# A change to a kernel

A Trainium2 kernel in Tile for eight cores. Each change is traced through the code before it is run; then its result is given, and at the end why.

## The inputs

From the reference program:

~~~python
D_MODEL = 1024
BATCH = 1
SEQ = 1024
DEPTH = 1
D_ATT = D_MODEL // 2
D_SSM = D_MODEL - D_ATT
HEAD_DIM = 64
ATT_HEADS = D_ATT // HEAD_DIM
ATT_KV_HEADS = 2
GQA = ATT_HEADS // ATT_KV_HEADS
KV_DIM = ATT_KV_HEADS * HEAD_DIM
L_CMP = 32
CMP_STRIDE = 16
L_SLC = 64
TOP_N = 8
WIN = 256
QBLK = 128
FORCE_SCORE = 1.0e4
NEG_INF = -1.0e30
SSM_HEAD_DIM = 64
SSM_HEADS = D_SSM // SSM_HEAD_DIM
SSM_GROUPS = 2
HEADS_PER_GROUP = SSM_HEADS // SSM_GROUPS
D_STATE = 128
CONV_W = 4
SSD_CHUNK = 128
D_CONV = D_SSM + 2 * SSM_GROUPS * D_STATE
N_EGROUPS = 4
EXPERTS_PER_GROUP = 4
N_EXPERTS = N_EGROUPS * EXPERTS_PER_GROUP
TOP_K_INNER = 2
D_EXPERT = 256
SPLIT_SIZES = (D_ATT, KV_DIM, KV_DIM, KV_DIM, KV_DIM, KV_DIM, KV_DIM, ATT_HEADS * 3, D_SSM, D_CONV, SSM_HEADS)
D_IN = sum(SPLIT_SIZES)
EPS = 1e-6
kernel_name = "nsa_ssd_hymba_hiermoe_trunk"
~~~

The reference program's inputs, by name, type and shape, before any split over the cores:

~~~text
x: bfloat16 [1, 1024, 1024]
attn_norm_w: bfloat16 [1, 1024]
w_in: bfloat16 [1, 1024, 2848]
q_norm_w: bfloat16 [1, 64]
k_norm_w: bfloat16 [1, 3, 64]
cmp_pe: bfloat16 [1, 2, 32, 64]
cmp_w1: bfloat16 [1, 2, 2048, 64]
cmp_w2: bfloat16 [1, 2, 64, 64]
attn_out_norm_w: bfloat16 [1, 512]
conv_w: bfloat16 [1, 4, 1024]
conv_b: bfloat16 [1, 1024]
dt_bias: bfloat16 [1, 8]
A_log: bfloat16 [1, 8]
D_skip: bfloat16 [1, 8]
ssm_norm_w: bfloat16 [1, 512]
w_out: bfloat16 [1, 1024, 1024]
ffn_norm_w: bfloat16 [1, 1024]
router_g_w: bfloat16 [1, 1024, 4]
router_g_b: bfloat16 [1, 4]
router_e_w: bfloat16 [1, 1024, 16]
router_e_b: bfloat16 [1, 16]
w_gate: bfloat16 [1, 16, 1024, 256]
w_up: bfloat16 [1, 16, 1024, 256]
w_down: bfloat16 [1, 16, 256, 1024]
~~~

## The kernel

This version passes the check below. Parts that the changes do not touch are left out, as marked.

~~~python
import numpy as np
from concourse import mybir
import concourse.bass as bass
F32 = mybir.dt.float32
BF = mybir.dt.bfloat16
H = mybir.dt.float16
AF = mybir.ActivationFunctionType
ALU = mybir.AluOpType
AX = mybir.AxisListType
GROUPS = [list(range(8))]
EPS = 1e-6
NEG = -60000.0
def input_shard_spec():
    ax = ("core_a", "core_b", "hbm")
    return {
        "w_gate": (None, ax, None, None),
        "w_up": (None, ax, None, None),
        "w_down": (None, ax, None, None),
    }
def _tables():
    slopes = np.exp2(-8.0 * (np.arange(8) + 1) / 8).astype(np.float32)
    p = np.arange(128)
# ... lines 23 to 62 left out
    st[:, 256:768] = np.tile(Mc.T, (1, 4))
    st[:, 768:896] = Wm
    st[:, 896:1408] = np.tile(Wm.T, (1, 4))
# ... lines 66 to 72 left out
def kernel(tc, ins, outs):
    nc = tc.nc
    V, S, G, T, SP = nc.vector, nc.scalar, nc.gpsimd, nc.tensor, nc.sync
# ... lines 76 to 80 left out
    with es:
        P0 = es.enter_context(tc.tile_pool(name="p0", bufs=1))
        pw = es.enter_context(tc.tile_pool(name="pw", bufs=2, space=bass.MemoryType.PSUM))
        pt = es.enter_context(tc.tile_pool(name="pt", bufs=1, space=bass.MemoryType.PSUM))
        pm = es.enter_context(tc.tile_pool(name="pm", bufs=1, space=bass.MemoryType.PSUM))
        px = es.enter_context(tc.tile_pool(name="px", bufs=2, space=bass.MemoryType.PSUM))
        po = es.enter_context(tc.tile_pool(name="po", bufs=2, space=bass.MemoryType.PSUM))
        es2 = es.enter_context(ExitStack())
        P1 = es2.enter_context(tc.tile_pool(name="p1", bufs=1))
        SC = es2.enter_context(tc.tile_pool(name="sc", bufs=2))
        es3 = ExitStack()
        PA = es3.enter_context(tc.tile_pool(name="pa", bufs=1, side="right"))
        cur = [P1]
        def sb(shape, dt, name, pool=None):
            return (pool or cur[0]).tile(shape, dt, name=name)
        def psw():
            return pw.tile([128, 512], F32, name="psw", tag="w")
        def pst():
            return pt.tile([128, 1024], H, name="pst", tag="t")
        def psm():
            return pm.tile([128, 512], F32, name="psm", tag="m")
        def psmt():
            return pm.tile([128, 1024], H, name="psmt", tag="m")
        def psx():
            return px.tile([128, 512], F32, name="psx", tag="x")
        def psxt():
            return px.tile([128, 1024], H, name="psxt", tag="x")
        def pso():
            return po.tile([128, 512], F32, name="pso", tag="o")
        def mm(out, l, r, start, stop, skip=False):
            return T.matmul(out, l, r, start=start, stop=stop, skip_group_check=skip)
# ... lines 112 to 123 left out
        W = sb([128, 8, 2848], BF, "W", PA)
# ... lines 125 to 140 left out
        QA = [sb([128, 4, 128], H, f"QA{g}") for g in range(2)]
        QAw = [sb([128, 4, 128], H, f"QAw{g}") for g in range(2)]
        mnd = [sb([128, 8, 105], H, f"mnd{i}") for i in range(2)]
# ... lines 144 to 172 left out
        KW = sb([128, 10, 514], H, "KW")
        G.memset(KW[:, 0:2, :], 0.0)
        ident = st[:, 0:128]
        Mc, McT, Wm, WmT = st[:, 128:256], st[:, 256:768], st[:, 768:896], st[:, 896:1408]
        tri, iota1 = stf[:, 0:128], stf[:, 264:392]
# ... lines 178 to 181 left out
        ones = sb([128, 128], F32, "ones", P0)
        V.memset(ones[:], 1.0)
        rs_n = [0]
        def rstd(ssq, n, rows, cols):
            rs_n[0] += 1
            t = sb([rows, cols], F32, f"rs{rs_n[0]}")
            V.tensor_scalar(t[:], ssq, 1.0 / n, EPS, ALU.mult, ALU.add)
            r = sb([rows, cols], F32, f"rr{rs_n[0]}")
            G.tensor_tensor(r[:], t[:], mhalf[0:rows, 0:cols], ALU.pow)
            return r
        def acc(ka, tile_ap):
            return (
                lambda g: ka[:, g, :],
                lambda g: tile_ap[:, g * 128:(g + 1) * 128],
                lambda g: tile_ap[:, 256 + g * 65:321 + g * 65],
                lambda g: tile_ap[:, 386 + g * 64:450 + g * 64],
            )
        mallw = sb([128, 8], F32, "mallw")
        malls = sb([128, 8], F32, "malls")
        m3 = sb([128, 8, 3], F32, "m3")
        def wm(h):
            g, hh = h // 4, h % 4
            ps = psx()
            mm(ps[:, 0:256], QAw[g][:, hh, :], KAw[:, 0:2, g, :], True, False, True)
            mm(ps[:, 256:384], QAw[g][:, hh, :], KAw[:, 2, g, :], False, False, True)
            mm(ps[:, 0:128], ident, Wm, False, False, True)
            mm(ps[:, 256:384], ident, Mc, False, True, True)
            V.tensor_reduce(mallw[:, h:h + 1], ps[:, 0:384], AX.X, ALU.max)
        def sel_units(g):
            def own():
                ps = psx()
                for hh in range(4):
                    mm(ps[:, hh * 128:(hh + 1) * 128], QA[g][:, hh, :], KAo[:, g, :], hh == 0, False, True)
                    mm(ps[:, hh * 128:(hh + 1) * 128], ident, Mc, False, hh == 3, True)
                V.tensor_reduce(m3[:, 4 * g:4 * g + 4, 2], ps[:].rearrange("p (h t) -> p h t", h=4), AX.X, ALU.max)
            def unit(hh, hf):
                ps = psx()
                mm(ps[:], QA[g][:, hh, :], KAs[:, 4 * hf:4 * hf + 4, g, :], True, True)
                V.tensor_reduce(m3[:, 4 * g + hh, hf:hf + 1], ps[:], AX.X, ALU.max)
            return [own] + [lambda hh=hh, hf=hf: unit(hh, hf) for hh in range(4) for hf in range(2)]
        def sel_max_done(g):
            V.tensor_reduce(malls[:, 4 * g:4 * g + 4], m3[:, 4 * g:4 * g + 4, :], AX.X, ALU.max)
        def put_max(Qa, mall, md, g):
            V.tensor_scalar(md[:, 4 * g:4 * g + 4, 96], mall[:, 4 * g:4 * g + 4], -1.0, None, ALU.mult)
            mf = md[:].rearrange("p h s -> p (h s)")
            ps = pst()
            for hh in range(4):
                h = 4 * g + hh
                T.transpose(ps[0:104, hh * 128:(hh + 1) * 128], mf[:, h * 104:h * 104 + 104], ident)
            S.copy(Qa[g][96:104], ps[96:104, 0:512].rearrange("p (h t) -> p h t", h=4))
        def steps(Qa, slots, mask_k, g):
            O = []
            pTs = {}
            def score(si):
                ka, kb = slots[si][0:2]
                p2 = psw()
                mk = mask_k.get(si)
                mm(p2[:], ka(g), Qa[g][:], True, False)
                mm(p2[:], kb(g), QB[:, 4 * g:4 * g + 4, :], False, mk is None)
                if mk is not None:
                    mm(p2[:], ident, mk, False, True)
                pTs[si] = SC.tile([128, 4, 128], H, name="pT", tag="pT", bufs=4)
                S.activation(pTs[si][:].rearrange("p h t -> p (h t)"), p2[:], AF.Exp)
            def value(si):
                if si == 0:
                    O.append(pso())
                vv, vl = slots[si][2:4]
                for hh in range(4):
                    mm(O[0][:, hh * 65:hh * 65 + 65], pTs[si][:, hh, :], vv(g), si == 0 and hh == 0, False, True)
                    mm(O[0][:, hh * 65:hh * 65 + 64], pTs[si][:, hh, :], vl(g), False, si == len(slots) - 1 and hh == 3, True)
            n = len(slots)
            out = [lambda: score(0)]
            for si in range(n):
                if si + 1 < n:
                    out.append(lambda si=si: score(si + 1))
                out.append(lambda si=si: value(si))
            def norm(nm, gi, first=False):
                cf = sb([128, 4], F32, f"cf{nm}{g}")
                ov = O[0][:, 0:260].rearrange("p (h e) -> p h e", e=65)
                V.reciprocal(cf[:], ov[:, :, 64])
                V.tensor_tensor(cf[:], cf[:], gt[:, 4 * g:4 * g + 4, gi], ALU.mult)
                tmp = SC.tile([128, 4, 64], F32, name="otmp", tag="otmp")
                if first:
                    return V.tensor_tensor(oat[:, 4 * g:4 * g + 4, :], ov[:, :, 0:64], cf[:].unsqueeze(2).to_broadcast([128, 4, 64]), ALU.mult)
                V.tensor_tensor(tmp[:], ov[:, :, 0:64], cf[:].unsqueeze(2).to_broadcast([128, 4, 64]), ALU.mult)
                V.tensor_add(oat[:, 4 * g:4 * g + 4, :], oat[:, 4 * g:4 * g + 4, :], tmp[:])
            return out, norm
        def merge(a, b):
            i = j = 0
            while i < len(a) or j < len(b):
                if j >= len(b) or (i < len(a) and i * len(b) <= j * len(a)):
                    a[i]()
                    i += 1
                else:
                    b[j]()
                    j += 1
        with tc.manual_schedule(engines={mybir.EngineType.PE, mybir.EngineType.DVE, mybir.EngineType.Activation, mybir.EngineType.Pool}):
# ... lines 279 to 283 left out
            uT = sb([128, 2, 8, 148], H, "uT", PA)
            def n1(xin, rows, nm):
                sq = SC.tile([128, 1024], BF, name="sq", tag="big")
                ss = sb([rows, 1], F32, "ss" + nm)
                S.activation(sq[0:rows, :], xin, AF.Square, accum_out=ss[:])
                u = SC.tile([128, 1024], F32, name="u32", tag="big2")
                V.tensor_tensor(u[0:rows, :], xin, nw[0:rows, :], ALU.mult)
                return u, rstd(ss[:], 1024, rows, 1)
            def n2h(u, r, rows):
                uh = SC.tile([128, 1024], H, name="uh", tag="uh")
                S.activation(uh[0:rows, :], u[0:rows, :], AF.Copy, scale=r[:, 0:1])
                return uh
            def n2l(u, r, rows, uh):
                ul = SC.tile([128, 1024], H, name="ul", tag="ul")
                V.scalar_tensor_tensor(ul[0:rows, :], u[0:rows, :], r[:, 0:1], uh[0:rows, :], ALU.mult, ALU.subtract)
                return ul
            def uT_own(i, t):
                ps = psxt()
                for k in range(8):
                    T.transpose(ps[:, k * 128:(k + 1) * 128], t[:, k * 128:(k + 1) * 128], ident)
                (V.tensor_copy if i == 0 else S.copy)(uT[:, i, :, 3:131], ps[:].rearrange("p (k t) -> p k t", k=8))
            def uT_halo(i, t):
                ps = psxt()
                for k in range(8):
                    T.transpose(ps[:, k * 20:k * 20 + 19], t[0:19, k * 128:(k + 1) * 128], ident[0:19, 0:19])
                pv = ps[:, 0:160].rearrange("p (k t) -> p k t", k=8)
                V.tensor_copy(uT[:, i, :, 0:3], pv[:, :, 0:3])
                V.tensor_copy(uT[:, i, :, 131:147], pv[:, :, 3:19])
# ... lines 312 to 329 left out
            sqk = SC.tile([128, 512], F32, name="sqk", tag="big")
# ... lines 331 to 333 left out
            kn = SC.tile([128, 4, 64], F32, name="kn", tag="kn")
            V.tensor_tensor(kn[:].rearrange("p (s g) d -> p s g d", s=2), kv4[:, :, 0:2, :], qkw[:, 128:256].rearrange("p (s d) -> p s d", s=2).unsqueeze(2).to_broadcast([128, 2, 2, 64]), ALU.mult)
            rk = rstd(ss[:, 8:12], 64, 128, 4)
            pp = px.tile([128, 1024], BF, name="ppe", tag="x")
# ... lines 338 to 350 left out
            def kcbuild(kv):
                for g in range(2):
                    for hf in range(2):
                        src = kc32[kv][:, g, 16 * hf:16 * hf + 128].rearrange("p (n l) -> p l n", l=16)
                        dh = kcb[kv][:, 16 * hf:16 * hf + 16, 8 * g:8 * g + 8]
                        (S.copy if kv else V.tensor_copy)(dh, src)
                        V.tensor_sub(kcb[kv][:, 16 * hf:16 * hf + 16, 16 + 8 * g:24 + 8 * g], src, dh)
# ... lines 358 to 360 left out
            def qmm(i):
                for k in range(8):
                    mm(psq[:], uT[:, i, k, 3:131], W[:, k, 0:512], k == 0 and i == 0, k == 7 and i == 1)
            qmm(0)
            knw = SC.tile([128, 4, 64], F32, name="knw", tag="kn")
# ... lines 366 to 371 left out
            for kv in range(2):
                ps2 = psx()
                for l in range(32):
                    mm(ps2[0:64, 0:33], w1[:, kv, l, :], kcb[kv][:, l, :], l == 0, l == 31)
                hps.append(ps2)
            qmm(1)
            def hfin(kv):
# ... lines 379 to 381 left out
                hx = sb([64, 16], F32, f"hx{kv}")
                V.scalar_tensor_tensor(hx[:], hp[:, 0:16], hp[:, 32:33], hp[:, 16:32], ALU.add, ALU.add)
                th = sb([64, 16], F32, f"th{kv}")
                S.activation(th[:], hx[:], AF.Tanh, scale=0.5)
                V.scalar_tensor_tensor(th[:], th[:], 1.0, hx[:], ALU.add, ALU.mult)
                h2 = sb([64, 2, 16], H, f"h2{kv}")
                V.tensor_scalar(h2[:, 0, :], th[:], 0.5, None, ALU.mult)
# ... lines 389 to 395 left out
            for j in range(4):
                T.transpose(psT[:, j * 128:(j + 1) * 128], ksrc[:, j].rearrange("p a d -> p (a d)"), ident)
            for s, pay in ((1, payw), (0, pays)):
                V.tensor_copy(pay[:, 0:256], psT[:, s * 256:(s + 1) * 256])
# ... lines 400 to 403 left out
            KS = sb([128, 8, 514], H, "KS")
            def ag_k(dst, pay, stm):
                with tc.collective(replica_groups=GROUPS, shared_outs=[dst], sems=1, stream=stm) as cc:
                    inc = cc.remote_dma_broadcast_einops(dst, pay[:], remote_sem=cc.sems[0], repeat="R p f -> S p R f")
                    cc.wait_inc(cc.sems[0], inc, acquire=[dst])
            ag_k(KW[:, 2:10, :], payw, "kw")
            KL = sb([128, 2, 514], H, "KL")
            SP.dma_start(out=KL[:], in_=KW[:, bass.ds(pid, 2), :])
            psc = psx()
            for kv in range(2):
                for g in range(2):
                    for i in range(2):
                        lo = kv * 128 + g * 64
                        mm(psc[0:8, lo:lo + 64], hid[kv][:, i, 8 * g:8 * g + 8], w2[:, kv, :], lo == 0 and i == 0, lo == 192 and i == 1, True)
            ck = sb([8, 256], F32, "ck")
            S.copy(ck[:], psc[0:8, 0:256])
            csq = sb([8, 128], F32, "csq")
            V.tensor_mul(csq[:], ck[:, 0:128], ck[:, 0:128])
            css = sb([8, 2], F32, "css")
            V.tensor_reduce(css[:], csq[:].rearrange("p (g d) -> p g d", g=2), AX.X, ALU.add)
            cr = rstd(css[:], 64, 8, 2)
            psg = psm()
            for k in range(8):
                for i in range(2):
                    mm(psg[:, 0:24], uT[:, i, k, 3:131], W[:, k, 1280:1304], k == 0 and i == 0, False, True)
                    mm(psg[:, 24:32], uT[:, i, k, 3:131], W[:, k, 2840:2848], False, k == 7 and i == 1, True)
            sqq = SC.tile([128, 512], F32, name="sqq", tag="big")
            S.activation(sqq[:, 0:512], psq[:], AF.Square)
            V.tensor_reduce(ss[:, 0:8], sqq[:, 0:512].rearrange("p (h d) -> p h d", h=8), AX.X, ALU.add)
            qw8 = sb([128, 64], F32, "qw8")
            V.tensor_scalar(qw8[:], qkw[:, 0:64], 0.125, None, ALU.mult)
            rq = rstd(ss[:, 0:8], 64, 128, 8)
            qn = SC.tile([128, 8, 64], F32, name="qn", tag="qn")
            V.tensor_tensor(qn[:], psq[:].rearrange("p (h d) -> p h d", h=8), qw8[:].unsqueeze(1).to_broadcast([128, 8, 64]), ALU.mult)
            gt = sb([128, 8, 3], F32, "gt")
            S.activation(gt[:], psg[:, 0:24].rearrange("p (h c) -> p h c", h=8), AF.Tanh, scale=0.5)
            V.tensor_scalar(gt[:], gt[:], 0.5, 0.5, ALU.mult, ALU.add)
            dtr = sb([128, 8], F32, "dtr")
            V.tensor_tensor(dtr[:], psg[:, 24:32], sv[:, 0:8], ALU.add)
            xa = sb([128, 8, 128], F32, "xa")
            xc = sb([128, 8, 131], F32, "xc")
            def xbc(grp):
                ps = psw()
                first, last = True, grp[-1]
                for a, ii in enumerate(grp):
                    for k in range(8):
                        for i in range(2):
                            mm(ps[:, a * 131:(a + 1) * 131], W[:, k, 1816 + 128 * ii:1944 + 128 * ii], uT[:, i, k, 0:131], first, ii == last and k == 7 and i == 1, True)
                            first = False
                S.copy(xc[:, grp[0]:last + 1, :], ps[:, 0:131 * len(grp)].rearrange("p (a t) -> p a t", t=131))
            def conv_v(grp):
                V.tensor_scalar(xc[:, grp[0]:grp[-1] + 1, 0:3], xc[:, grp[0]:grp[-1] + 1, 0:3], tab[:, 56:57], None, ALU.mult)
                for ii in grp:
                    S.activation(xa[:, ii, :], xc[:, ii, 0:128], AF.Identity, bias=cw[:, 4, ii:ii + 1], scale=cw[:, 0, ii:ii + 1])
                for j in range(1, 4):
                    for ii in grp:
                        V.scalar_tensor_tensor(xa[:, ii, :], xc[:, ii, j:j + 128], cw[:, j, ii:ii + 1], xa[:, ii, :], ALU.mult, ALU.add)
            def conv_g(lo):
                V.tensor_scalar(xc[:, lo:lo + 2, 0:3], xc[:, lo:lo + 2, 0:3], tab[:, 56:57], None, ALU.mult)
                ctmp = SC.tile([128, 2, 128], F32, name="ctmp", tag="ctmp", bufs=1)
                for j in range(4):
                    wj = cw[:, j, lo:lo + 2].unsqueeze(2).to_broadcast([128, 2, 128])
                    G.tensor_tensor((ctmp if j else xa[:, lo:lo + 2])[:], xc[:, lo:lo + 2, j:j + 128], wj, ALU.mult)
                    G.tensor_tensor(xa[:, lo:lo + 2], xa[:, lo:lo + 2], cw[:, 4, lo:lo + 2].unsqueeze(2).to_broadcast([128, 2, 128]) if j == 0 else ctmp[:], ALU.add)
            xbc((0, 1, 2))
            ckn = sb([8, 2, 64], F32, "ckn")
# ... lines 470 to 479 left out
            for i in range(6):
                T.transpose(ps[:, i * 8:i * 8 + 8], csrc[:, i].rearrange("p g d -> p (g d)"), ident[0:8, 0:8])
            pc = sb([128, 48], H, "pc")
            V.tensor_copy(pc[:], ps[:, 0:48])
# ... lines 484 to 487 left out
            qnw = SC.tile([128, 8, 64], F32, name="qnw", tag="qn")
# ... lines 489 to 492 left out
            pp = pm.tile([128, 1024], BF, name="pcw", tag="m")
            T.transpose(pp[:, 0:40], cw_r[:], identb[0:40, 0:40])
            cw = sb([128, 5, 8], F32, "cw")
            V.tensor_scalar(cw[:], pp[:, 0:40].rearrange("p (j i) -> p j i", j=5), 0.5, None, ALU.mult)
            dt = sb([128, 8], F32, "dt")
            S.activation(dt[:], dtr[:], AF.Softplus)
            An = sb([128, 8], F32, "An")
            S.activation(An[:], sv[:, 8:16], AF.Exp)
            G.tensor_copy(KAo[0:64], pays[0:64, 0:256].rearrange("p (g t) -> p g t", g=2))
            G.tensor_copy(KAw[0:64, 2], payw[0:64, 0:256].rearrange("p (g t) -> p g t", g=2))
# ... lines 503 to 515 left out
            xbc((3, 4, 5))
            conv_v((0, 1, 2))
            conv_g(4)
            QB = sb([128, 8, 128], H, "QB")
            ps = pst()
            for h in range(8):
                T.transpose(ps[:, h * 128:(h + 1) * 128], qsrc[:, h].rearrange("p a d -> p (a d)"), ident)
            pv = ps[:].rearrange("p (h t) -> p h t", h=8)
            S.copy(QB[:], pv)
            for hf in range(2):
                G.tensor_copy(KAs[0:64, 4 * hf:4 * hf + 4], KS[0:64, 4 * hf:4 * hf + 4, 0:256].rearrange("p s (g t) -> p s g t", g=2))
            for g in range(2):
                V.tensor_copy(QAw[g][0:64], QB[64:128, 4 * g:4 * g + 4])
            kcv = kcg[:].rearrange("p r (a n) -> p r a n", a=6)
            psS = psx()
            for h in range(8):
                g = h // 4
                mm(psS[:, h * 64:(h + 1) * 64], QB[:, h, :], kcv[:, :, g, :], h == 0, False, True)
                mm(psS[:, h * 64:(h + 1) * 64], QB[:, h, :], kcv[:, :, 2 + g, :], False, False, True)
            mm(psS[:], ident, tabh[:], False, True, True)
            wslots = [acc(KAw[:, 0], KL[:, 0, :]), acc(KAw[:, 1], KL[:, 1, :]), acc(KAw[:, 2], payw[:])]
            sslots = [acc(KAs[:, r], KS[:, r, :]) for r in range(8)] + [acc(KAo, pays)]
            w0, wn0 = steps(QAw, wslots, {0: WmT, 2: McT}, 0)
            w1_, wn1 = steps(QAw, wslots, {0: WmT, 2: McT}, 1)
            sc3 = psS[:].rearrange("p (h n) -> p h n", h=8)
            mc = sb([128, 8], F32, "mc")
            V.tensor_reduce(mc[:], sc3, AX.X, ALU.max)
            V.tensor_scalar(mc[:], mc[:], -30000.0, None, ALU.max)
            sc2 = SC.tile([128, 8, 64], F32, name="sc2", tag="sc")
            V.tensor_tensor(sc2[:], sc3, mc[:].unsqueeze(2).to_broadcast([128, 8, 64]), ALU.subtract)
            ec = SC.tile([128, 8, 64], F32, name="ec", tag="ec")
            S.activation(ec[:], sc2[:], AF.Exp)
            xbc((6, 7))
            for g in range(2):
                S.copy(QA[g][0:64], QB[64:128, 4 * g:4 * g + 4])
            conv_g(6)
            pdm = pso()
            def dummy(n):
                for i in range(n):
                    mm(pdm[:], wrm[:, 0:128], wrm[:], True, True)
            dummy(4)
            wm(0)
            dummy(4)
            sm = sb([128, 8], F32, "sm")
            V.tensor_reduce(sm[:], ec[:], AX.X, ALU.add)
            V.tensor_scalar(sm[:], sm[:], 1e-30, None, ALU.max)
            V.reciprocal(sm[:], sm[:])
            pcm = SC.tile([128, 8, 64], F32, name="pcm", tag="ec")
            V.tensor_tensor(pcm[:], ec[:], sm[:].unsqueeze(2).to_broadcast([128, 8, 64]), ALU.mult)
            wm(1)
            dummy(6)
            pch = sb([128, 8, 64], H, "pch")
            S.copy(pch[:], pcm[:])
            imp = sb([128, 2, 64], F32, "imp")
            V.tensor_reduce(imp[:], pcm[:].rearrange("p (g h) n -> p g n h", g=2), AX.X, ALU.add)
            i4 = imp[:].rearrange("p g (j a) -> p g j a", a=4)
            sco = sb([128, 2, 16], F32, "sco")
            V.tensor_reduce(sco[:], i4, AX.X, ALU.add)
            V.scalar_tensor_tensor(sco[:], i4[:, :, :, 3], -0.5, sco[:], ALU.mult, ALU.add)
            V.scalar_tensor_tensor(sco[:, :, 1:16], i4[:, :, 0:15, 3], 0.5, sco[:, :, 1:16], ALU.mult, ALU.add)
            V.tensor_tensor(sco[:], sco[:], tab[:, 0:16].unsqueeze(1).to_broadcast([128, 2, 16]), ALU.mult)
            V.tensor_tensor(sco[:], sco[:], tab[:, 16:32].unsqueeze(1).to_broadcast([128, 2, 16]), ALU.add)
            mx8 = sb([128, 2, 8], F32, "mx8")
            bsrc = sb([128, 2, 80], H, "bsrc")
            V.memset(bsrc[:], 0.0)
            slm = sb([128, 2, 16], F32, "slm")
            for g in range(2):
                V.max(mx8[:, g, :], sco[:, g, :])
                V.scalar_tensor_tensor(slm[:, g, :], sco[:, g, :], mx8[:, g, 7:8], tab[:, 32:48], ALU.is_ge, ALU.mult)
            V.tensor_scalar(bsrc[:, :, 64:80], slm[:], -NEG, NEG, ALU.mult, ALU.add)
            conv_v((3,))
            a = sb([128, 8], F32, "a")
            V.scalar_tensor_tensor(a[:], dt[:], -1.0, An[:], ALU.mult, ALU.mult)
            psa = psm()
            mm(psa[:, 0:8], tri, a[:], True, False, True)
            mm(psa[:, 8:16], ones[:], a[:], False, True, True)
            acs = sb([128, 16], F32, "acs")
            V.tensor_copy(acs[:], psa[:, 0:16])
            nacs = sb([128, 8], F32, "nacs")
            V.tensor_scalar(nacs[:], acs[:, 0:8], -1.0, None, ALU.mult)
            dec = sb([128, 8], F32, "dec")
            V.tensor_sub(dec[:], acs[:, 8:16], acs[:, 0:8])
            S.activation(dec[:], dec[:], AF.Exp)
            ein = sb([128, 8], F32, "ein")
            S.activation(ein[:], acs[:, 0:8], AF.Exp)
            zs = sb([128, 512], F32, "zs")
            psz = psm()
            def zmm(k):
                for i in range(2):
                    mm(psz[:], uT[:, i, k, 3:131], W[:, k, 1304:1816], k == 0 and i == 0, k == 7 and i == 1)
            def z_fin():
                S.activation(zs[:], psz[:], AF.Tanh, scale=0.5)
                V.scalar_tensor_tensor(zs[:], zs[:], 1.0, psz[:], ALU.add, ALU.mult)
            wm(2)
            for k in range(4):
                zmm(k)
            wm(3)
            for k in range(4, 8):
                zmm(k)
            psb = pst()
            for g in range(2):
                T.transpose(psb[0:80, g * 128:(g + 1) * 128], bsrc[:, g, :], ident)
            for g in range(2):
                V.tensor_copy(QA[g][64:80], psb[64:80, g * 128:(g + 1) * 128].unsqueeze(1).to_broadcast([16, 4, 128]))
            put_max(QAw, mallw, mnd[0], 0)
            xb = sb([128, 8, 128], H, "xb")
            xbl = sb([128, 4, 128], H, "xbl")
            def x_act():
                xth = SC.tile([128, 1024], F32, name="xth", tag="big2")
                xaf = xa[:].rearrange("p i t -> p (i t)")
                S.activation(xth[:], xaf, AF.Tanh)
                xl = SC.tile([128, 1024], F32, name="xl", tag="big2")
                V.scalar_tensor_tensor(xl[:], xth[:], 1.0, xaf, ALU.add, ALU.mult)
                S.copy(xb[:].rearrange("p i t -> p (i t)"), xl[:])
                G.tensor_sub(xbl[:].rearrange("p i t -> p (i t)"), xl[:, 0:512], xb[:, 0:4].rearrange("p i t -> p (i t)"))
            oat = sb([128, 8, 64], F32, "oat")
            vcs = sb([128, 2, 8, 8], H, "vcs")
            vcm = sb([64, 2, 128], H, "vcm")
            pcT = sb([64, 8, 128], H, "pcT")
            def vc_t():
                ps = pst()
                for i in range(2):
                    V.tensor_copy(vcs[:, i], kcv[:, :, 4 + i, :])
                    T.transpose(ps[0:64, i * 128:(i + 1) * 128], vcs[:, i].rearrange("p r n -> p (r n)"), ident)
                V.tensor_copy(vcm[:], ps[0:64, 0:256].rearrange("p (i d) -> p i d", i=2))
            def pc_t():
                ps = pst()
                for h in range(8):
                    T.transpose(ps[0:64, h * 128:(h + 1) * 128], pch[:, h, :], ident)
                S.copy(pcT[:], ps[0:64].rearrange("p (h t) -> p h t", h=8))
            u0, u1 = sel_units(0), sel_units(1)
            es3.close()
            PL = es.enter_context(tc.tile_pool(name="pl", bufs=1, side="right", reuse_waits="tile"))
            wo = sb([128, 8, 1024], BF, "wo", PL)
            SP.dma_start(out=wo[:], in_=ins["w_out"][0].rearrange("(k p) n -> p k n", p=128))
            Lm = sb([128, 8, 128], H, "Lm", PL)
            GT = sb([128, 2, 128], F32, "GT", PL)
            psy_ = []
            def d_cb():
                pcb = psm()
                for g in range(2):
                    mm(pcb[:, g * 128:(g + 1) * 128], xb[:, 4 + g, :], xb[:, 6 + g, :], g == 0, g == 1, True)
                S.copy(GT[:].rearrange("p g t -> p (g t)"), pcb[:, 0:256])
            def d_seg(g):
                ps = psm()
                for hh in range(4):
                    h = 4 * g + hh
                    mm(ps[:, hh * 128:(hh + 1) * 128], a[:, h:h + 1].to_broadcast([128, 128]), tri, hh == 0, False, True)
                mm(ps[:], ident, McT, False, True, True)
                sg = SC.tile([128, 4, 128], F32, name="sg", tag="uh")
                for hh in range(4):
                    S.activation(sg[:, hh, :], ps[:, hh * 128:(hh + 1) * 128], AF.Exp, bias=nacs[:, 4 * g + hh:4 * g + hh + 1])
                V.tensor_tensor(Lm[:, 4 * g:4 * g + 4, :], sg[:], GT[:, g, :].unsqueeze(1).to_broadcast([128, 4, 128]), ALU.mult)
            def d_y():
                psy = psm()
                psy_.append(psy)
                for h in range(8):
                    mm(psy[:, h * 64:(h + 1) * 64], Lm[:, h, :], Xh[:, h, :], h == 0, h == 7, True)
# ... lines 674 to 678 left out
            Xd = sb([128, 8, 64], H, "Xd", PL)
            stp = sb([128, 8, 33], mybir.dt.int32, "stp", PL)
            stg = sb([128, 8, 33], mybir.dt.int32, "stg", PL)
            ys = sb([128, 8, 64], F32, "ys", PL)
            sing = sb([128, 8, 64], H, "sing", PL)
            def xs_hi():
                ps = psmt()
                for ii in range(6):
                    T.transpose(ps[:, ii * 128:(ii + 1) * 128], xb[:, ii, :], ident)
                V.tensor_copy(xsB[:], ps[:, 512:768].rearrange("p (i t) -> p i t", i=2))
                S.copy(xs32[:].rearrange("p h d -> p (h d)"), ps[:, 0:512])
            def xs_lo():
                ps = psmt()
                for ii in range(4):
                    T.transpose(ps[:, ii * 128:(ii + 1) * 128], xbl[:, ii, :], ident)
                V.tensor_tensor(xs32[:].rearrange("p h d -> p (h d)"), xs32[:].rearrange("p h d -> p (h d)"), ps[:, 0:512], ALU.add)
            def x_dt():
                G.tensor_tensor(Xf[:], xs, dt[:].unsqueeze(2).to_broadcast([128, 8, 64]), ALU.mult)
                S.copy(Xh[:], Xf[:])
                G.tensor_tensor(Xd[:], Xf[:], dec[:].unsqueeze(2).to_broadcast([128, 8, 64]), ALU.mult)
                G.tensor_tensor(ys[:], xs, sv[:, 16:24].unsqueeze(2).to_broadcast([128, 8, 64]), ALU.mult)
            def ocmp():
                psO = pso()
                for h in range(8):
                    g = h // 4
                    for i in range(2):
                        mm(psO[:, h * 64:(h + 1) * 64], pcT[:, h, :], vcm[:, i, g * 64:(g + 1) * 64], h == 0 and i == 0, h == 7 and i == 1, True)
                tmp = SC.tile([128, 8, 64], F32, name="ocm", tag="qn")
                V.tensor_tensor(tmp[:], psO[:].rearrange("p (h d) -> p h d", h=8), gt[:, :, 0:1].to_broadcast([128, 8, 64]), ALU.mult)
                V.tensor_add(oat[:], oat[:], tmp[:])
            def states():
                pss = psm()
                for g in range(2):
                    mm(pss[:, g * 256:(g + 1) * 256], xsB[:, g, :], Xd[:, 4 * g:4 * g + 4, :], g == 0, g == 1, True)
                S.copy(stp[:, :, 0:32].bitcast(H), pss[:].rearrange("p (h d) -> p h d", h=8))
                V.tensor_copy(stp[:, :, 32:33].bitcast(F32), acs[:, 8:16].unsqueeze(2))
                with tc.collective(replica_groups=GROUPS, shared_outs=[stg[:]], sems=1, stream="c3") as cc:
                    inc = cc.remote_dma_broadcast_einops(stg[:], stp[:], remote_sem=cc.sems[0], rearrange="R p S f -> S p R f")
                    cc.wait_inc(cc.sems[0], inc, acquire=[stg[:]])
            def scan():
                eat = sb([128, 8], F32, "eat")
                S.activation(eat[:].unsqueeze(2), stg[:, :, 32:33].bitcast(F32), AF.Exp)
                sin = sb([128, 8, 64], F32, "sin", PL)
                V.memset(sin[:, 0, :], 0.0)
                for r in range(7):
                    V.scalar_tensor_tensor(sin[:, r + 1, :], sin[:, r, :], eat[:, r:r + 1], stg[:, r, 0:32].bitcast(H), ALU.mult, ALU.add)
                sinh = sb([128, 8, 64], H, "sinh", PL)
                V.tensor_copy(sinh[:], sin[:])
                with tc.collective(replica_groups=GROUPS, shared_outs=[sing[:]], sems=1, stream="c4") as cc:
                    inc = cc.remote_dma_broadcast_einops(sing[:], sinh[:], remote_sem=cc.sems[0], rearrange="R p S f -> S p R f")
                    cc.wait_inc(cc.sems[0], inc, acquire=[sing[:]])
            def y_off():
                psf = psm()
                for g in range(2):
                    mm(psf[:, g * 256:(g + 1) * 256], xb[:, 6 + g, :], sing[:, 4 * g:4 * g + 4, :], g == 0, g == 1, True)
                V.tensor_tensor(yo[:], psf[:].rearrange("p (h d) -> p h d", h=8), ein[:].unsqueeze(2).to_broadcast([128, 8, 64]), ALU.mult)
                V.tensor_add(yo[:], yo[:], ys[:])
                V.scalar_tensor_tensor(yz[:], yo[:].rearrange("p h d -> p (h d)"), 0.5, zs[:], ALU.mult, ALU.mult)
            def y_add():
                V.tensor_tensor(ys[:], ys[:], psy_[0][:].rearrange("p (h d) -> p h d", h=8), ALU.add)
            yo = sb([128, 8, 64], F32, "yo", PL)
            yz = sb([128, 512], F32, "yz", PL)
# ... lines 741 to 745 left out
            def norm_y():
                so = sb([128, 2], F32, "so_y")
                sq = SC.tile([128, 512], F32, name="sqo", tag="big")
                for g in range(2):
                    S.activation(sq[:, g * 256:(g + 1) * 256], yz[:, g * 256:(g + 1) * 256], AF.Square, accum_out=so[:, g:g + 1])
                m32 = SC.tile([128, 512], F32, name="m32", tag="ul")
                V.tensor_tensor(m32[:], yz[:], onw[:, 512:1024], ALU.mult)
                r = rstd(so[:], 256, 128, 2)
                for g in range(2):
                    sl = slice(g * 256, (g + 1) * 256)
                    ml = slice(512 + g * 256, 768 + g * 256)
                    S.activation(mix[:, 0, ml], m32[:, sl], AF.Copy, scale=r[:, g:g + 1])
                    V.scalar_tensor_tensor(mix[:, 1, ml], m32[:, sl], r[:, g:g + 1], mix[:, 0, ml], ALU.mult, ALU.subtract)
            def mixT(hf, i):
                ps = pst()
                for k in range(4):
                    kk = hf * 4 + k
                    T.transpose(ps[:, k * 128:(k + 1) * 128], mix[:, i, kk * 128:(kk + 1) * 128], ident)
                V.tensor_copy(mT[:, i, hf * 4:hf * 4 + 4, :], ps[:, 0:512].rearrange("p (k t) -> p k t", k=4))
            def half_a(g):
                sl = slice(g * 256, (g + 1) * 256)
                src = oat[:, 4 * g:4 * g + 4, :].rearrange("p h d -> p (h d)")
                S.activation(sq_a[:, sl], src, AF.Square, accum_out=so_a[:, g:g + 1])
                V.tensor_tensor(m32_a[:, sl], src, onw[:, sl], ALU.mult)
            wg = sb([128, 2, 8, 256], BF, "wg", PL)
            wu = sb([128, 2, 8, 256], BF, "wu", PL)
            wd = sb([128, 2, 2, 1024], BF, "wd", PL)
            def w_load(e, after):
                for w in (wg[0:1, e, 0, 0:2], wu[0:1, e, 0, 0:2], wd[0:1, e, 0, 0:2]):
                    G.tensor_copy(w, after)
                SP.dma_start(out=wg[:, e], in_=ins["w_gate"][0, e].rearrange("(k p) f -> p k f", p=128))
                SP.dma_start(out=wu[:, e], in_=ins["w_up"][0, e].rearrange("(k p) f -> p k f", p=128))
                SP.dma_start(out=wd[:, e], in_=ins["w_down"][0, e].rearrange("(k p) f -> p k f", p=128))
            dmx = []
            def pdummy(n):
                ps = psx()
                for i in range(n):
                    mm(ps[:], ident, McT, i == 0, i == n - 1)
            merge(u0[0:5], [lambda: wm(4), lambda: wm(5)] + w0[0:4] + [lambda: wm(6), lambda: wm(7)])
            x_act()
            merge(u0[5:], w0[4:])
            sel_max_done(0)
            put_max(QA, malls, mnd[1], 0)
            put_max(QAw, mallw, mnd[0], 1)
            wn0("w", 2, True)
            z_fin()
            pdummy(5)
            s0, sn0 = steps(QA, sslots, {8: McT}, 0)
            s1, sn1 = steps(QA, sslots, {8: McT}, 1)
            fill = u1[0:2] + [xs_hi] + u1[2:4] + w1_[0:2] + [xs_lo] + u1[4:6] + w1_[2:4] + [x_dt, vc_t] + u1[6:9] + w1_[4:] + [pc_t, lambda: wn1("w", 2, True), d_cb, states]
            merge(s0, fill)
            sel_max_done(1)
            put_max(QA, malls, mnd[1], 1)
            sn0("s", 1)
            pdummy(5)
            fill = [ocmp, lambda: d_seg(0), scan, lambda: w_load(0, stg[0:1, 0, 0:1].bitcast(H)), lambda: w_load(1, sing[0:1, 0, 0:2]), lambda: d_seg(1), lambda: half_a(0), d_y, y_add, lambda: None, y_off, norm_y, lambda: mixT(1, 0), lambda: mixT(1, 1)]
            merge(s1, fill)
            po_ = [psx(), psx()]
            def oproj(ks, iis, first, last):
                for nh in range(2):
                    for i in iis:
                        for k in ks:
                            mm(po_[nh][:], mT[:, i, k, :], wo[:, k, nh * 512:(nh + 1) * 512], first and i == iis[0] and k == ks[0], last and i == iis[-1] and k == ks[-1])
            sn1("s", 1)
            oproj((4, 5, 6, 7), (0, 1), True, False)
            half_a(1)
            V.tensor_add(so_a[:, 0:1], so_a[:, 0:1], so_a[:, 1:2])
            r = rstd(so_a[:, 0:1], 512, 128, 1)
            S.activation(mix[:, 0, 0:512], m32_a[:], AF.Copy, scale=r[:, 0:1])
            mixT(0, 0)
            V.scalar_tensor_tensor(mix[:, 1, 0:512], m32_a[:], r[:, 0:1], mix[:, 0, 0:512], ALU.mult, ALU.subtract)
            oproj((0, 1, 2, 3), (0,), False, False)
            mixT(0, 1)
            hres = sb([128, 1024], F32, "hres", P0)
            for nh in range(2):
                for k in range(4):
                    mm(po_[nh][:], mT[:, 1, k, :], wo[:, k, nh * 512:(nh + 1) * 512], False, k == 3)
                V.tensor_tensor(hres[:, nh * 512:(nh + 1) * 512], po_[nh][:], xt[:, nh * 512:(nh + 1) * 512], ALU.add)
        es2.close()
        PB = es.enter_context(tc.tile_pool(name="pb", bufs=1, reuse_waits="tile"))
        SB = es.enter_context(tc.tile_pool(name="sb2", bufs=2, reuse_waits="tile"))
        cur[0] = PB
        s2 = sb([128, 3], F32, "s2")
        hw = sb([128, 1024], F32, "hw")
        for nh in range(2):
            cs = slice(nh * 512, nh * 512 + 512)
            sq = sb([128, 512], BF, f"sq2{nh}")
            S.activation(sq[:], hres[:, cs], AF.Square, accum_out=s2[:, nh:nh + 1])
            V.tensor_tensor(hw[:, cs], hres[:, cs], fw[:, cs], ALU.mult)
        V.tensor_add(s2[:, 2:3], s2[:, 0:1], s2[:, 1:2])
        r2 = rstd(s2[:, 2:3], 1024, 128, 1)
# ... lines 837 to 839 left out
        ps = pst()
        for nh in range(2):
            cs = slice(nh * 512, nh * 512 + 512)
            S.activation(u2h[:, cs], hw[:, cs], AF.Copy, scale=r2[:, 0:1])
            for k in range(4 * nh, 4 * nh + 4):
                T.transpose(ps[:, k * 128:(k + 1) * 128], u2h[:, k * 128:(k + 1) * 128], ident)
        pv = ps[:].rearrange("p (k t) -> p k t", k=8)
        V.tensor_copy(u2T[0][:, 0:4], pv[:, 0:4])
# ... lines 848 to 851 left out
        ps = psmt()
        for k in range(8):
            T.transpose(ps[:, k * 128:(k + 1) * 128], u2l[:, k * 128:(k + 1) * 128], ident)
        V.tensor_copy(u2T[1][:], ps[:].rearrange("p (k t) -> p k t", k=8))
        ps = psw()
        for i in range(2):
            for k in range(8):
                mm(ps[:, 0:20], u2T[i][:, k, :], wr[:, k, :], i == 0 and k == 0, i == 1 and k == 7)
        lg = sb([128, 20], F32, "lg")
        V.tensor_tensor(lg[:], ps[:, 0:20], sv[:, 24:44], ALU.add)
        gm = sb([128, 1], F32, "gm")
        V.tensor_reduce(gm[:], lg[:, 0:4], AX.X, ALU.max)
        gmk = sb([128, 4], F32, "gmk")
        V.tensor_scalar(gmk[:], lg[:, 0:4], gm[:], None, ALU.is_ge)
        pcs = psm()
        mm(pcs[:, 0:4], tri, gmk[:], True, False, True)
        mm(pcs[:, 4:8], ones[:], gmk[:], False, True, True)
        s4 = sb([128, 4], F32, "s4")
        V.tensor_tensor(s4[:], pcs[:, 0:4], gmk[:], ALU.mult)
        oh = sb([128, 4, 128], H, "oh")
        V.tensor_tensor(oh[:], iota1.unsqueeze(1).to_broadcast([128, 4, 128]), s4[:].unsqueeze(2).to_broadcast([128, 4, 128]), ALU.is_equal)
        def dispatch(sl, nm):
            pay = PB.tile([128, 2, 8, 4, 64], H, name="pay" + nm, tag="pay")
            xg = sb([128, 2, 8, 4, 64], H, "xg" + nm)
            for hf in range(2):
                for kk in range(2):
                    ps = psx() if kk else psw()
                    for j in range(2):
                        k = 4 * hf + 2 * kk + j
# ... lines 881 to 895 left out
        gsum = sb([128, 1], F32, "gsum")
        S.activation(ge[:], lg[:, 0:4], AF.Exp, bias=ngm[:], accum_out=gsum[:])
        gb = sb([128, 4], F32, "gb")
        V.tensor_scalar(gb[:], gmk[:], 1e30, -1e30, ALU.mult, ALU.add)
        el = sb([128, 16], F32, "el")
        V.tensor_tensor(el[:].rearrange("p (g e) -> p g e", g=4), lg[:, 4:20].rearrange("p (g e) -> p g e", g=4), gb[:].unsqueeze(2).to_broadcast([128, 4, 4]), ALU.add)
        e8 = sb([128, 8], F32, "e8")
        V.max(e8[:], el[:])
        nt1 = sb([128, 1], F32, "nt1")
        V.tensor_scalar(nt1[:], e8[:, 0:1], -1.0, None, ALU.mult)
        ee = sb([128, 17], F32, "ee")
        S.activation(ee[:, 0:16], el[:], AF.Exp, bias=nt1[:])
        S.activation(ee[:, 16:17], e8[:, 1:2], AF.Exp, bias=nt1[:])
        den = sb([128, 1], F32, "den")
        V.scalar_tensor_tensor(den[:], ee[:, 16:17], 1.0, gsum[:], ALU.add, ALU.mult)
        V.reciprocal(den[:], den[:])
        cmb = sb([128, 16], F32, "cmb")
# ... lines 913 to 917 left out
        def weights(sl, nm):
            pay = PB.tile([128, 8, 130], H, name="payc" + nm, tag="payc")
            cg = PB.tile([128, 8, 130], H, name="cg" + nm, tag="cg")
# ... lines 921 to 932 left out
        PT = sb([64, 2, 4, 128], H, "PT")
        def unperm(i):
            ps = pst()
            for g in range(4):
                T.transpose(ps[0:64, g * 128:(g + 1) * 128], oh[:, g, 64 * i:64 * i + 64], ident)
            V.tensor_copy(PT[:, i], ps[0:64, 0:512].rearrange("p (g t) -> p g t", g=4))
        hTA = sb([128, 2, 2, 8, 64], BF, "hTA")
        hTB = sb([128, 2, 2, 8, 64], BF, "hTB")
        NQ = 4
        CW = 1024 // NQ
        def gate_up(hT, xg, cg):
            for e in range(2):
                for f in range(2):
                    pg = psw()
                    for k in range(8):
                        mm(pg[:], wg[:, e, k, f * 128:(f + 1) * 128], xg[:, k // 4, :, k % 4, :], k == 0, k == 7)
                    pu = psx()
                    for k in range(8):
                        mm(pu[:], wu[:, e, k, f * 128:(f + 1) * 128], xg[:, k // 4, :, k % 4, :], k == 0, k == 7)
                    sg_ = SB.tile([128, 512], BF, name="sgl", tag="sgl")
                    S.activation(sg_[:], pg[:], AF.Silu)
                    sc_ = SB.tile([128, 512], BF, name="sgc", tag="sgc")
                    V.tensor_mul(sc_[:].rearrange("p (r t) -> p r t", r=8), sg_[:].rearrange("p (r t) -> p r t", r=8), cg[:, :, e * 64:(e + 1) * 64])
                    V.tensor_mul(hT[:, e, f], sc_[:].rearrange("p (r t) -> p r t", r=8), pu[:].rearrange("p (r t) -> p r t", r=8))
        def down(hT, cs, w, dst):
            for b in range(4):
                ps = psx() if b % 2 else psw()
                for j in range(4):
                    mm(ps[:, 0:w], hT[:, j // 2, j % 2, 2 * b:2 * b + 2, :], wd[:, j // 2, j % 2, cs], j == 0, j == 3)
                V.tensor_copy(dst[:, 2 * b, :], ps[0:64, 0:w])
                S.copy(dst[:, 2 * b + 1, :], ps[64:128, 0:w])
# ... lines 964 to 966 left out
        V.tensor_reduce(flf[:], cgA[0:1, :, 128], AX.X, ALU.max)
        flag = sb([1, 1], mybir.dt.int32, "flag")
        V.tensor_scalar(flag[:], flf[:], 64.5, None, ALU.is_gt)
        E_ = mybir.EngineType
        more = nc.values_load(flag[0:1, 0:1], engines=[E_.PE, E_.DVE, E_.Activation, E_.Pool])
        with tc.If(more > 0):
# ... lines 973 to 976 left out
            for q in range(2):
                cs = slice(q * 512, (q + 1) * 512)
                ypB = PB.tile([64, 8, 512], BF, name=f"ypB{q}", tag="ypB")
                down(hTB, cs, 512, ypB[:])
                yrB = PB.tile([64, 8, 512], BF, name=f"yrB{q}", tag="yrB")
# ... lines 982 to 985 left out
                for r in range(8):
                    mm(ps[:], PT[:, 1, r // 2, :], yrB[:, r, :], r == 0, r == 7)
                V.tensor_tensor(hres[:, cs], hres[:, cs], ps[:], ALU.add)
        yrs = {}
        def send(q):
            cs = slice(q * CW, (q + 1) * CW)
            yp = PB.tile([64, 8, CW], BF, name=f"yp{q}", tag="yp", bufs=4)
            down(hTA, cs, CW, yp[:])
            yrs[q] = PB.tile([64, 8, CW], BF, name=f"yr{q}", tag="yr", bufs=4)
            with tc.collective(replica_groups=GROUPS, shared_outs=[yrs[q][:]], sems=1, stream=f"y{q}") as cc:
                inc = cc.remote_dma_broadcast_einops(yrs[q][:], yp[:], remote_sem=cc.sems[0], rearrange="R p S n -> S p R n")
                cc.wait_inc(cc.sems[0], inc, acquire=[yrs[q][:]])
        def finish(q):
            cs = slice(q * CW, (q + 1) * CW)
            ps = pso()
            for r in range(8):
                mm(ps[:, 0:CW], PT[:, 0, r // 2, :], yrs[q][:, r, :], r == 0, r == 7)
            oq = sb([128, CW], BF, f"oq{q}", PB)
            V.tensor_tensor(oq[:], hres[:, cs], ps[:, 0:CW], ALU.add)
            og = PB.tile([128, 8, CW], BF, name=f"og{q}", tag="og", bufs=3)
            with tc.collective(replica_groups=GROUPS, shared_outs=[og[:]], sems=1, stream=f"o{q}") as cc:
                inc = cc.remote_dma_broadcast_einops(og[:], oq[:], remote_sem=cc.sems[0], repeat="R p n -> S p R n")
                cc.wait_inc(cc.sems[0], inc, acquire=[og[:]])
            SP.dma_start(out=outs[0][0].rearrange("(r p) n -> p r n", p=128)[:, :, cs], in_=og[:])
# ... lines 1010 to 1017 left out
~~~

## The check

Each version is built for the chip and then run in the instruction-level simulator with its race detector on. The run must end, and the outputs must be finite and agree with the reference within bounds. A version can fail by a data race, a semaphore race, a deadlock, NaN or inf, wrong values, a read of memory that it has not written, or a refusal by the build. The simulator fills memory that was never written with NaN and refuses most reads of bytes that still belong to an earlier tile. Tile gives a tile its slot at its first write; tiles of one tag take their slots in the order in which the code first writes them, while other ready work may be reordered; a deadlock over slots is found when the kernel is built.

## Change 1, to the kernel above

~~~diff
--- before.py
+++ after.py
@@ -563,7 +563,16 @@
             pcm = SC.tile([128, 8, 64], F32, name="pcm", tag="ec")
             V.tensor_tensor(pcm[:], ec[:], sm[:].unsqueeze(2).to_broadcast([128, 8, 64]), ALU.mult)
             wm(1)
-            dummy(6)
+            zs = sb([128, 512], F32, "zs")
+            psz = psm()
+            def zmm(k):
+                for i in range(2):
+                    mm(psz[:], uT[:, i, k, 3:131], W[:, k, 1304:1816], k == 0 and i == 0, k == 7 and i == 1)
+            def z_fin():
+                S.activation(zs[:], psz[:], AF.Tanh, scale=0.5)
+                V.scalar_tensor_tensor(zs[:], zs[:], 1.0, psz[:], ALU.add, ALU.mult)
+            for k in range(8):
+                zmm(k)
             pch = sb([128, 8, 64], H, "pch")
             S.copy(pch[:], pcm[:])
             imp = sb([128, 2, 64], F32, "imp")
@@ -583,47 +592,21 @@
                 V.max(mx8[:, g, :], sco[:, g, :])
                 V.scalar_tensor_tensor(slm[:, g, :], sco[:, g, :], mx8[:, g, 7:8], tab[:, 32:48], ALU.is_ge, ALU.mult)
             V.tensor_scalar(bsrc[:, :, 64:80], slm[:], -NEG, NEG, ALU.mult, ALU.add)
-            conv_v((3,))
-            a = sb([128, 8], F32, "a")
-            V.scalar_tensor_tensor(a[:], dt[:], -1.0, An[:], ALU.mult, ALU.mult)
-            psa = psm()
-            mm(psa[:, 0:8], tri, a[:], True, False, True)
-            mm(psa[:, 8:16], ones[:], a[:], False, True, True)
-            acs = sb([128, 16], F32, "acs")
-            V.tensor_copy(acs[:], psa[:, 0:16])
-            nacs = sb([128, 8], F32, "nacs")
-            V.tensor_scalar(nacs[:], acs[:, 0:8], -1.0, None, ALU.mult)
-            dec = sb([128, 8], F32, "dec")
-            V.tensor_sub(dec[:], acs[:, 8:16], acs[:, 0:8])
-            S.activation(dec[:], dec[:], AF.Exp)
-            ein = sb([128, 8], F32, "ein")
-            S.activation(ein[:], acs[:, 0:8], AF.Exp)
-            zs = sb([128, 512], F32, "zs")
-            psz = psm()
-            def zmm(k):
-                for i in range(2):
-                    mm(psz[:], uT[:, i, k, 3:131], W[:, k, 1304:1816], k == 0 and i == 0, k == 7 and i == 1)
-            def z_fin():
-                S.activation(zs[:], psz[:], AF.Tanh, scale=0.5)
-                V.scalar_tensor_tensor(zs[:], zs[:], 1.0, psz[:], ALU.add, ALU.mult)
-            wm(2)
-            for k in range(4):
-                zmm(k)
-            wm(3)
-            for k in range(4, 8):
-                zmm(k)
             psb = pst()
             for g in range(2):
                 T.transpose(psb[0:80, g * 128:(g + 1) * 128], bsrc[:, g, :], ident)
             for g in range(2):
                 V.tensor_copy(QA[g][64:80], psb[64:80, g * 128:(g + 1) * 128].unsqueeze(1).to_broadcast([16, 4, 128]))
-            put_max(QAw, mallw, mnd[0], 0)
+            conv_v((3,))
+            wm(2)
+            wm(3)
             xb = sb([128, 8, 128], H, "xb")
             xbl = sb([128, 4, 128], H, "xbl")
-            def x_act():
-                xth = SC.tile([128, 1024], F32, name="xth", tag="big2")
-                xaf = xa[:].rearrange("p i t -> p (i t)")
+            xth = SC.tile([128, 1024], F32, name="xth", tag="big2")
+            xaf = xa[:].rearrange("p i t -> p (i t)")
+            def x1():
                 S.activation(xth[:], xaf, AF.Tanh)
+            def x2():
                 xl = SC.tile([128, 1024], F32, name="xl", tag="big2")
                 V.scalar_tensor_tensor(xl[:], xth[:], 1.0, xaf, ALU.add, ALU.mult)
                 S.copy(xb[:].rearrange("p i t -> p (i t)"), xl[:])
@@ -776,30 +759,51 @@
                 SP.dma_start(out=wg[:, e], in_=ins["w_gate"][0, e].rearrange("(k p) f -> p k f", p=128))
                 SP.dma_start(out=wu[:, e], in_=ins["w_up"][0, e].rearrange("(k p) f -> p k f", p=128))
                 SP.dma_start(out=wd[:, e], in_=ins["w_down"][0, e].rearrange("(k p) f -> p k f", p=128))
-            dmx = []
-            def pdummy(n):
-                ps = psx()
-                for i in range(n):
-                    mm(ps[:], ident, McT, i == 0, i == n - 1)
-            merge(u0[0:5], [lambda: wm(4), lambda: wm(5)] + w0[0:4] + [lambda: wm(6), lambda: wm(7)])
-            x_act()
-            merge(u0[5:], w0[4:])
+            for f in u0[0:2]:
+                f()
+            put_max(QAw, mallw, mnd[0], 0)
+            wm(4)
+            u0[2]()
+            x1()
+            wm(5)
+            u0[3]()
+            x2()
+            wm(6)
+            wm(7)
+            z_fin()
+            merge(u0[4:], w0)
+            a = sb([128, 8], F32, "a")
+            V.scalar_tensor_tensor(a[:], dt[:], -1.0, An[:], ALU.mult, ALU.mult)
+            psa = psm()
+            mm(psa[:, 0:8], tri, a[:], True, False, True)
+            mm(psa[:, 8:16], ones[:], a[:], False, True, True)
+            acs = sb([128, 16], F32, "acs")
+            V.tensor_copy(acs[:], psa[:, 0:16])
+            nacs = sb([128, 8], F32, "nacs")
+            V.tensor_scalar(nacs[:], acs[:, 0:8], -1.0, None, ALU.mult)
+            dec = sb([128, 8], F32, "dec")
+            V.tensor_sub(dec[:], acs[:, 8:16], acs[:, 0:8])
+            S.activation(dec[:], dec[:], AF.Exp)
+            ein = sb([128, 8], F32, "ein")
+            S.activation(ein[:], acs[:, 0:8], AF.Exp)
             sel_max_done(0)
             put_max(QA, malls, mnd[1], 0)
             put_max(QAw, mallw, mnd[0], 1)
+            xs_hi()
+            xs_lo()
+            x_dt()
             wn0("w", 2, True)
-            z_fin()
-            pdummy(5)
             s0, sn0 = steps(QA, sslots, {8: McT}, 0)
             s1, sn1 = steps(QA, sslots, {8: McT}, 1)
-            fill = u1[0:2] + [xs_hi] + u1[2:4] + w1_[0:2] + [xs_lo] + u1[4:6] + w1_[2:4] + [x_dt, vc_t] + u1[6:9] + w1_[4:] + [pc_t, lambda: wn1("w", 2, True), d_cb, states]
+            fill = u1[0:3] + w1_[0:3] + u1[3:5] + [vc_t] + w1_[3:] + u1[5:7] + [states, pc_t, lambda: wn1("w", 2, True)] + u1[7:] + [d_cb]
             merge(s0, fill)
             sel_max_done(1)
             put_max(QA, malls, mnd[1], 1)
             sn0("s", 1)
-            pdummy(5)
-            fill = [ocmp, lambda: d_seg(0), scan, lambda: w_load(0, stg[0:1, 0, 0:1].bitcast(H)), lambda: w_load(1, sing[0:1, 0, 0:2]), lambda: d_seg(1), lambda: half_a(0), d_y, y_add, lambda: None, y_off, norm_y, lambda: mixT(1, 0), lambda: mixT(1, 1)]
+            fill = [lambda: d_seg(0), scan, ocmp, lambda: d_seg(1), lambda: half_a(0), d_y, y_add, y_off, norm_y, lambda: w_load(0, stg[0:1, 0, 0:1].bitcast(H)), lambda: w_load(1, sing[0:1, 0, 0:2])]
             merge(s1, fill)
+            mixT(1, 0)
+            mixT(1, 1)
             po_ = [psx(), psx()]
             def oproj(ks, iis, first, last):
                 for nh in range(2):
~~~

### Trace

1. The diff, in order.
 - After `wm(1)`: `dummy(6)` goes; `zs`, `psz` (PSUM tag "m"), `zmm`, `z_fin` move up, and all eight `zmm` run there.
 - After `bsrc`: the `a`/`psa`/`acs`/`nacs`/`dec`/`ein` block leaves. `psb` now precedes `conv_v((3,))`, `wm(2)`, `wm(3)`; `put_max(QAw, mallw, mnd[0], 0)` leaves.
 - `x_act` becomes `x1` and `x2`, with `xth` and `xaf` outside (tag "big2").
 - The section after `w_load` is reordered: `u0`, `wm(4..7)`, `x1`, `x2` and `z_fin` by hand, then `merge(u0[4:], w0)`, the `a` block, maxima, `xs_hi`, `xs_lo`, `x_dt`, `wn0`. `pdummy` is removed.
 - Both fill lists change; `w_load` goes to the end of the second; the `mixT(1, ·)` calls follow that merge.

2. Tag "m" has one bank slot. Does any other tile of the tag come between `psz`'s first matmul and `z_fin`? The code between uses `psx` (`wm`, `own`, `unit`) and `pst` (`psb`, `put_max`); `x1`, `x2` and `conv_v` use no PSUM. Nothing there calls `psm` or `psmt`. `psa = psm()` now follows `z_fin`, whose last reader is `V.scalar_tensor_tensor(zs[:], zs[:], 1.0, psz[:], ...)`. The old order was `psa`, then `psz`; now it is `psz`, `psa`, `xs_hi`, `xs_lo`, `states`, `d_cb`. Each is evacuated by its own copy before the next is written, so the slot sequence has no cycle.

3. The accumulation in `psz`: start at k=0, i=0, then fifteen matmuls, stop at k=7, i=1. No other matmul shares the bank, so a `first_mm` clear elsewhere cannot touch it. The Trainium skill's PSUM page confines the clear to the bank and quadrants written.

4. `zmm` reads `uT` and `W` from pool PA. It runs before `es3.close()`, so PL's later reuse of those bytes follows these reads. `z_fin` runs after the close but reads only `psz` and `zs`.

5. Row maxima. `put_max(QAw, mallw, mnd[0], 0)` needs columns 0..3 of `mallw`: `wm(0)`, `wm(1)`, then `wm(2)`, `wm(3)` all precede it. It writes `QAw[0][96:104]`; `wm(0..3)` read those rows of `QAw[0]` earlier, and `wm(4..7)` read `QAw[1]`. `put_max(..., mnd[0], 1)` comes after `wm(7)`. `w0` starts after group 0's rows are in place; `w1_` runs in the fill, after group 1's.

6. `u0` has nine entries. Calls 0, 1, 2, 3 and then `u0[4:]` cover 0..8 once each. `own` and `unit` read `QA[0][64:80]`, written by the `V.tensor_copy` from `psb`. All three slots of `m3` for heads 0..3 are filled before `sel_max_done(0)`. For `u1`, the slices 0:3, 3:5, 5:7 and 7: cover nine; `sel_max_done(1)` follows the merge.

7. `x1` reads all of `xa`. Rows 0..2 come from `conv_v((0, 1, 2))`, 4..5 from `conv_g(4)`, 6..7 from `conv_g(6)`, 3 from `conv_v((3,))`; all come before. Tag "big2" has two slots, and the first writes are `xth` in `x1`, then `xl` in `x2`. The earlier `u32` tiles had their readers long before. `x2` writes `xb` and `xbl` before `xs_hi`, `xs_lo` and `d_cb` read them.

8. Late `a` block: who needs it earlier? `x_dt` reads `dec`, `states` reads `acs`, `d_seg` reads `a` and `nacs`, `y_off` reads `ein`. All are called after it. The closures look up kernel-scope names; `a` in `merge` and in `xbc` is local there, so no rebinding reaches `d_seg`.

9. First fill: 3+3+2+1+3+2+3+2+1 = 20 entries against 18 of `s0`. `w1_` has six: score 0, score 1, value 0, score 2, value 1, value 2; slices 0:3 and 3: keep the order, and `wn1` comes after value 2. Tag "pT" has four slots: `s0` holds at most two, `w1_` at most two, total four. Could fixed rotation break this? In the passing order `w1_`'s second tile lives from fill entry 6 to entry 17, across about four scores of `s0` and one of `w1_`, so rotation by four would already have failed there; slots come from the free pool. The new order holds that tile for a shorter span.

10. Tag "o", two slots: `pdm` (last written by the second `dummy(4)`), `w0`'s tile, then `s0`'s at its third step, then `w1_`'s. `wn0` reads `w0`'s tile before `merge(s0, fill)`, so at most two are live. `wn1` frees one inside the fill and `sn0` the other before `merge(s1, ...)`. Then `s1` and `ocmp` take one each, and `ocmp` evacuates its own.

11. `oat`: `wn0` and `wn1` with `first=True` write its two halves; `sn0` adds, then `ocmp` adds to all. `half_a(0)` stands after `ocmp` in the second fill, so group 0 is complete there. Group 1 gets `sn1` before `half_a(1)`. `ocmp` reads `pcT` and `vcm`, from `pc_t` and `vc_t` in the first fill.

12. SSM chain: `xs_hi` writes `xsB` and `xs32`, `xs_lo` adds, `x_dt` makes `Xf`, `Xh`, `Xd` and `ys`. `states` then reads `Xd`. `d_cb` ends the first fill, and `d_seg(0)` reads `GT` afterwards. `d_y` follows both `d_seg` calls. `psy` stays live until `y_add`, and no "m" tile is written between; `y_off` comes next. `y_off` reads `sing` after `scan`.

13. Can the collectives stall in a ring? Each core sends `stp` in `states` before anything reads `stg` in `scan`; the same holds for `sinh` and `sing`. The order c3 then c4 is the same on all cores. `x_dt`'s Pool work precedes `states`, as it did before. `w_load` on Pool follows `norm_y`'s `rstd` and reads `stg` and `sing`, both already filled; its DMAs feed `gate_up` much later. A peer's write into `stg`, in bytes that held PA data, is gated by the collective's handshake through `shared_outs`, which the diff keeps.

14. `mixT(1, 0)` and `mixT(1, 1)` run after the merge, hence after `norm_y`, and before `oproj((4, 5, 6, 7), ...)` reads `mT`. `x_act`, `pdummy` and `dmx` have no remaining caller in the printed lines. Lines 741 to 745 are left out; `mix`, `mT`, `so_a`, `sq_a` and `m32_a` have no printed allocation, and the diff does not edit those lines.

15. No fault was found. The riskiest change is the long hold of `psz` in a one-slot tag; it is closed because `z_fin()` stands before `psa = psm()` with no other "m" tile between. Next is the moved `dec`/`acs` block, closed by its place before `x_dt` and `states`. The forecast is that the reordering keeps every producer ahead of its readers and passes.

Verdict before the run: it passes the check (chance of passing: 90 in 100).

### Result

The version passed the check.

## Why change 1 passed

A near version deadlocked:

~~~text
concourse.bass_interp.DeadlockException: Deadlock detected!
Tile psm_1101 (needed by I-1102, InstMatmult from kernel.py::111) is waiting for a slot of tag 'm' of pool 'pm' (bufs=1); all of that tag's slots are held by psm_895.
If the tiles on a line above must be live at the same time, raise bufs= for their tag or give some of them another tag.
Core 0, ins I-1103, InstMatmult from kernel.py::111 deadlocked waiting for instruction I-1102, InstMatmult from kernel.py::111 to start in instruction I-1103
Core 0, ins I-1105, InstTensorCopy from kernel.py::780 deadlocked waiting for instruction I-1102, InstMatmult from kernel.py::111 to complete in instruction I-1105
[cut]
~~~

From that version to this one:

~~~diff
--- before.py
+++ after.py
@@ -771,4 +771,5 @@
             wm(6)
             wm(7)
+            z_fin()
             merge(u0[4:], w0)
             a = sb([128, 8], F32, "a")
@@ -793,5 +794,4 @@
             x_dt()
             wn0("w", 2, True)
-            z_fin()
             s0, sn0 = steps(QA, sslots, {8: McT}, 0)
             s1, sn1 = steps(QA, sslots, {8: McT}, 1)
~~~

The tightest place is PSUM tag "m". `pm` has `bufs=1`, and this change opens `psz` early: all eight `zmm` calls run there. The tile stays held until its last reader, the `V.scalar_tensor_tensor` in `z_fin`. The next "m" tile is `psa`. In this version `z_fin()` follows `wm(7)` and precedes `psa = psm()`, so the bank is free by then; everything between uses tags "x", "t", "w" or "o".

The near version called `z_fin()` only after `wn0("w", 2, True)`. Its message says that `psm_1101` waits for a slot of tag 'm' held by `psm_895`. Counted from the near diff's hunk, the waiting InstTensorCopy is `V.tensor_copy(acs[:], psa[:, 0:16])`, so `psm_1101` is `psa`; `psm_895` is `psz`, since the two versions differ only in where `z_fin`, its last reader, stands. The cycle, read from the code: the copy needs the `psa` matmul, the matmul needs the slot, and the slot needs `z_fin`, whose Vector instruction stands behind that copy on an engine listed in `manual_schedule`. The later `xs_hi` and `xs_lo` also need "m".

The rule comes from the message and the code: one slot, so on an engine listed in `manual_schedule` the holder's last read must be issued before that engine's work that depends on the next tile. The kernel before change 1 finished with `psa` before writing `psz`, and `z_fin()` preceded the fill holding `xs_hi`.

The trace in hindsight. The forecast was right. Step 2 decided it: it named the one-slot tag, listed what comes between, and placed `z_fin`'s last reader before `psa`, the very order the near version broke. Step 15 ranked it first.

Step 9 is false in one count: "about four scores of `s0`". With 23 fill entries against 18 steps, five scores run in that span (steps 5, 7, 9, 11 and 13, counted from 0), plus one of `w1_`. Its 20 and 18 for the new order recount correctly.

Step 13's "gated by the collective's handshake" rests on tool behaviour not printed. The pass settles that doubt for the simulator only; a chip was not run.

To carry over. When a reorder opens a PSUM tile of a `bufs=1` tag earlier, find its last reader and check that it is issued before the first write of the next tile of that tag and before any same-engine instruction that depends on that tile.
